# A change to a kernel

A Trainium2 kernel in raw Bass. Each change is traced through the code before it is run; then its result is given, and at the end why.

## The inputs

From the reference program:

~~~python
D_MODEL = 1024
BATCH = 1
SEQ = 1024
DEPTH = 2
DEC_BATCH = 8
DEC_SEQ = 8
PAST_LEN = 2048
PAGE_SIZE = 128
N_EVEN = (DEPTH + 1) // 2
N_ODD = DEPTH // 2
HEAD_DIM = 64
NSA_HEADS = 8
NSA_KV_HEADS = 2
NSA_GROUP = NSA_HEADS // NSA_KV_HEADS
CMP_BLOCK = 64
SEL_BLOCK = CMP_BLOCK
CMP_HIDDEN = 64
SEL_TOPK = 16
NSA_WINDOW = 512
SEL_FORCE = 1.0e4
SSM_HEADS = 8
SSM_HEAD_DIM = 64
SSM_D_INNER = SSM_HEADS * SSM_HEAD_DIM
SSM_GROUPS = 2
SSM_STATE = 128
SSM_CONV = 4
SSM_CHUNK = 128
SSM_CONV_DIM = SSM_D_INNER + 2 * SSM_GROUPS * SSM_STATE
SWA_HEADS = 16
SWA_KV_HEADS = 2
SWA_GROUP = SWA_HEADS // SWA_KV_HEADS
SWA_WINDOW = 128
FFN_HIDDEN = -(-8 * D_MODEL // (3 * 256)) * 256
Q_BLK = 128
RMS_EPS = 1e-6
NSA_WIDTH = NSA_HEADS * HEAD_DIM
NSA_KV_WIDTH = 2 * NSA_KV_HEADS * HEAD_DIM
EVEN_SPLITS = (NSA_WIDTH, NSA_KV_WIDTH, NSA_KV_WIDTH, NSA_KV_WIDTH, 3 * NSA_HEADS, SSM_D_INNER, SSM_CONV_DIM, SSM_HEADS)
EVEN_PROJ = sum(EVEN_SPLITS)
F32 = jnp.float32
~~~

The reference program's inputs, by name, type and shape:

~~~text
x_prompt: float32 [1, 1024, 1024]
x_sample: float32 [8, 8, 1024]
cache_nsa_cmp_kv: float32 [1, 160, 128, 2, 2, 64]
cache_nsa_slc_kv: float32 [1, 160, 128, 2, 2, 64]
state_nsa_win_kv: float32 [1, 8, 512, 2, 2, 64]
state_ssm: float32 [1, 8, 8, 64, 128]
state_ssm_conv: float32 [1, 8, 3, 1024]
state_swa_kv: float32 [1, 8, 128, 2, 2, 64]
page_table: int32 [8, 16]
norm_mix: float32 [2, 1024]
norm_ffn: float32 [2, 1024]
norm_final: float32 [1024]
w_in_even: float32 [1, 1024, 2848]
w_out_even: float32 [1, 1024, 1024]
cmp_pe_k: float32 [1, 64, 64]
cmp_w1_k: float32 [1, 64, 64, 64]
cmp_w2_k: float32 [1, 64, 64]
cmp_pe_v: float32 [1, 64, 64]
cmp_w1_v: float32 [1, 64, 64, 64]
cmp_w2_v: float32 [1, 64, 64]
ssm_conv_w: float32 [1, 4, 1024]
ssm_conv_b: float32 [1, 1024]
ssm_dt_bias: float32 [1, 8]
ssm_a_log: float32 [1, 8]
ssm_d: float32 [1, 8]
ssm_norm: float32 [1, 512]
w_in_odd: float32 [1, 1024, 1280]
w_out_odd: float32 [1, 1024, 1024]
swa_sinks: float32 [1, 16]
w_gate_up: float32 [2, 1024, 5632]
w_down: float32 [2, 2816, 1024]
~~~

## The kernel

This version passes the check below. Parts that the changes do not touch are left out, as marked.

~~~python
from contextlib import ExitStack
import numpy as np
import concourse.bass as bass
from concourse import mybir
F32 = mybir.dt.float32
F32R = mybir.dt.float32r
I32 = mybir.dt.int32
ALU = mybir.AluOpType
ACT = mybir.ActivationFunctionType
AX_X = mybir.AxisListType.X
P = 128
HALF = 64
D_MODEL = 1024
KC = D_MODEL // P
SEQ = 1024
NB = 8
DL = 8
TS = NB * DL
T = SEQ + TS
# ... lines 20 to 25 left out
HD = 64
G = 2
# ... lines 28 to 66 left out
def constants():
# ... lines 68 to 71 left out
    s0, s1 = slopes(G * R0), slopes(G * R1)
# ... lines 73 to 95 left out
    dn = t[:, None, None] - (j % DL)[None, None]
# ... lines 97 to 107 left out
    dn = t[:, None, None] - (j % DL)[None, None]
# ... lines 109 to 135 left out
        self.engine, self.sem, self.n = engine, sem, 0
# ... lines 137 to 140 left out
def build(nc, d, const):
    ctx = ExitStack()
    with ctx:
        def sb(name, shape, dt=F32):
            return ctx.enter_context(nc.sbuf_tensor(name, shape, dt))
        sems = {}
        def sem(name):
            if name not in sems:
                sems[name] = ctx.enter_context(nc.semaphore(name))
            return sems[name]
        x0, h0, kv0, q0, z0, b0, w0 = 0, 8704, 17408, 24536, 28888, 33240, 42160
# ... lines 152 to 164 left out
        arena = sb("arena", [P, ARENA])
        def at(start, *shape, parts=P):
            size = int(np.prod(shape))
            v = arena[0:parts, start:start + size]
            if len(shape) == 2:
                v = v.rearrange("p (a b) -> p a b", a=shape[0])
            if len(shape) == 3:
                v = v.rearrange("p (a b c) -> p a b c", a=shape[0], b=shape[1])
            if len(shape) == 4:
                v = v.rearrange("p (a b c e) -> p a b c e", a=shape[0], b=shape[1], c=shape[2])
            return v
# ... lines 176 to 189 left out
        ident = sb("ident", [P, P])
# ... lines 191 to 208 left out
        small = sb("small", [P, 64])
        ps = ctx.enter_context(nc.psum_tensor("ps", [P, 8, 512], F32))
# ... lines 211 to 318 left out
        CONV_W, CONV_B = 44, 76
# ... lines 320 to 333 left out
        cst = sqr[:].rearrange("p a b -> p (a b)")
# ... lines 335 to 364 left out
        def load(e, name, after=None):
# ... lines 366 to 380 left out
        def setup_dve(dve, E):
# ... lines 382 to 384 left out
            nc.vector.tensor_copy(sinkx.rearrange("p (h t) -> p h t", t=DL),
                                  row24[0:1, 0:16].unsqueeze(2).to_broadcast([1, 16, DL])).then_inc(sem("sinkx_set"), 1)
# ... lines 387 to 473 left out
        def load_pe(pe, E):
            for i in range(NT):
# ... lines 476 to 480 left out
                for c in range(KC):
                    mm = nc.tensor.transpose(ps[:, 2 * (i % 2) + c // 4, (c % 4) * n:(c % 4 + 1) * n],
                                             xin[i % 2][0:n, c * P:(c + 1) * P], ident[0:n, 0:n])
# ... lines 484 to 491 left out
        def load_act(act, E):
            for i in range(NT):
                n = tile_n(i)
                act.wait_ge(sem("x_used"), i + 1)
                nc.scalar.copy(xT[:, 4:8, i * P:i * P + n],
                               ps[:, 2 * (i % 2) + 1, 0:4 * n].rearrange("p (c t) -> p c t", c=4))\
                    .then_inc(sem("x_copied_a"), 1)
        rs_flat = rstd[:].rearrange("p a b -> p (a b)")[:, 0:T]
# ... lines 500 to 507 left out
        def norm_act(act, E, N):
# ... lines 509 to 511 left out
            for s, (a, b) in enumerate(SPLIT):
                i = nc.scalar.activation(rs_flat[:, a:b], ps[:, s, 0:b - a], ACT.Ln, scale=1.0 / N["width"], bias=eps_c[:])
            E.chain(i)
            nc.scalar.activation(rs_flat, rs_flat, ACT.Exp, scale=-0.5).then_inc(sem("norm_rstd"), 1)
            if N["split"]:
                for c in range(N["n"]):
                    act.wait_ge(sem("norm_raw"), E.after("norm_raw") + 1)
                    nc.scalar.copy(h_hi[c][:], h_raw[:, c]).then_inc(sem("norm_hi"), 1)
        def norm_dve(dve, E, N):
            v = nc.vector
            for c in range(1, N["n"], 2):
                dve.wait_ge(sem("norm_sq"), E.after("norm_sq", 2) + 2)
                v.tensor_tensor(N["sq"](c), N["sq"](c), N["sq"](c - 1), ALU.add).then_inc(sem("norm_pair"), 1)
# ... lines 525 to 559 left out
        def token_major_out(E, ns, copy, which, widths, dst):
            unit = 0
            for m, n in enumerate(widths):
                for i in range(NT):
# ... lines 564 to 567 left out
                    else:
                        E.unit_wait(s)
                        copy(dst[0:tile_n(i), i, m * 256:m * 256 + n], ps[0:tile_n(i), 3 * s, 0:n])\
# ... lines 571 to 583 left out
        def proj0_out(E, which, scaled, copy):
            for u, (kind, c) in enumerate(EVEN):
# ... lines 586 to 589 left out
                for j, (a, b) in enumerate(SPLIT):
# ... lines 591 to 593 left out
                    elif kind == "z":
                        i = copy(zT[:, c, a:b], src)
                    elif kind == "dt":
                        i = copy(dtraw[:, a:b], src)
                    else:
                        e = min(b, SEQ)
                        i = copy(xbc[:, c, XPAD + a:XPAD + e], src[:, 0:e - a])
                        if b > SEQ:
                            dst = xbc[:, c, XS0:].rearrange("p (b t) -> p b t", b=NB)[:, :, XPAD:]
                            i = copy(dst, src[:, SEQ - a:].rearrange("p (b t) -> p b t", b=NB))
                i.then_inc(unit_free[which], 1)
        def proj0_act(act, E):
            token_major_out(E, nc.scalar, nc.scalar.copy, 0, KV_WIDTHS, kvt)
            proj0_out(E, 0, nc.scalar.mul, nc.scalar.copy)
# ... lines 608 to 613 left out
        def prep_pe(pe, E):
            loaded(pe, "prep_in")
            for c in range(XC):
                mm = nc.tensor.transpose(ps[:, 0, c * 24:(c + 1) * 24], conv_in[:, c * P:(c + 1) * P], ident[0:24, 0:24])
            mm.then_inc(sem("conv_tr"), 1)
            pe.wait_ge(sem("conv_packed"), 1)
            for c in range(XC):
                mm = nc.tensor.transpose(ps[0:27, 1 + c // 4, (c % 4) * P:(c % 4 + 1) * P], conv_pack[:, c], ident[:])
            mm.then_inc(sem("conv_tr"), 1)
            pe.wait_ge(sem("dt_done"), 1)
            for i in range(NT):
                n = tile_n(i)
                nc.tensor.transpose(ps[0:n, 3, i * 16:i * 16 + 8], hv[4][:, i * P:i * P + n], ident[0:SH, 0:SH])
                mm = nc.tensor.transpose(ps[0:n, 3, i * 16 + 8:i * 16 + 16], acum[:, i * P:i * P + n], ident[0:SH, 0:SH])
            mm.then_inc(sem("dtok_tr"), 1)
        def prep_act(act, E):
# ... lines 630 to 634 left out
            nc.scalar.activation(hv[1], hv[1], ACT.Exp, scale=-1.0).then_inc(sem("exp_dt"), 1)
        def prep_dve(dve, E):
            v, ch = nc.vector, E.chain
            ch(v.tensor_scalar(hv[0], dtraw, head_c[:, 0:1], None, ALU.add))
# ... lines 639 to 649 left out
            ch(v.tensor_scalar(hv[2], hv[1], 2.0, None, ALU.add))
            ch(v.reciprocal(hv[2], hv[2]))
# ... lines 652 to 654 left out
            for k in (13, 11, 9, 7, 5, 3):
                ch(v.scalar_tensor_tensor(out=hv[3], in0=hv[3], scalar=1.0 / k, in1=hv[2], op0=ALU.add, op1=ALU.mult))
            ch(v.scalar_tensor_tensor(out=hv[3], in0=hv[3], scalar=1.0, in1=hv[1], op0=ALU.add, op1=ALU.mult))
            ch(v.scalar_tensor_tensor(out=hv[4], in0=hv[3], scalar=2.0, in1=hv[4], op0=ALU.mult, op1=ALU.add))
            ch(v.tensor_scalar(hv[0], hv[4], head_c[:, 2:3], None, ALU.mult))
            loaded(dve, "prep_in")
            v.tensor_tensor_scan(acum, hv[5], hv[0], 0.0, ALU.mult, ALU.add).then_inc(sem("dt_done"), 1)
# ... lines 662 to 696 left out
        def conv_act(act, E):
            act.wait_ge(sem("conv_stored"), 32)
            for c in range(XC):
                for out, taps in conv_taps(c):
                    i = nc.scalar.activation(out, taps[0], ACT.Identity, scale=cols[:, CONV_W + c:CONV_W + c + 1],
                                             bias=cols[:, CONV_B + c:CONV_B + c + 1])
# ... lines 703 to 706 left out
        def conv_dve(dve, E):
            for c in range(XC):
                dve.wait_ge(sem("conv_first"), c + 1)
                for k in range(1, CONV):
                    w = cols[:, CONV_W + k * XC + c:CONV_W + k * XC + c + 1]
                    for out, taps in conv_taps(c):
                        i = nc.vector.scalar_tensor_tensor(out=out, in0=taps[k], scalar=w, in1=out,
                                                           op0=ALU.mult, op1=ALU.add)
# ... lines 715 to 723 left out
        def ssm_pe(pe, E):
            loaded(pe, "ssm_in")
            for c in range(NT):
# ... lines 727 to 730 left out
                for j in range(4):
                    nc.tensor.transpose(ps[0:n, 0, j * P:(j + 1) * P], xc[:, j, t], ident[:])
                for g in range(G):
                    nc.tensor.transpose(ps[0:n, 1, g * P:(g + 1) * P], xc[:, 4 + g, t], ident[:])
                    nc.tensor.matmul(ps[0:n, 2, g * P:g * P + n], xc[:, 4 + g, t], xc[:, 6 + g, t], start=True, stop=True)
                if c == PT:
                    nc.tensor.matmul(ps[0:TS, 1, 256:264], last_tok, dtok[0:TS, PT, 8:16], start=True, stop=True)
                    for h in range(SH):
                        j = h // 2
                        nc.tensor.matmul(ps[h % 2 * HD:(h % 2 + 1) * HD, 1, 272 + 8 * j:280 + 8 * j],
                                         ident[0:SH, h:h + 1].to_broadcast([SH, HD]),
                                         acum[:, SEQ + DL - 1:T:DL], start=True, stop=True)
                for h in range(SH):
                    mm = nc.tensor.matmul(ps[:, 3 + h // 4, (h % 4) * n:(h % 4 + 1) * n],
                                          ident[0:SH, h:h + 1].to_broadcast([SH, P]), acum[:, t], start=True, stop=True)
# ... lines 746 to 759 left out
                if c == PT - 1:
                    pe.wait_ge(sem("ssm_post_out"), PT)
                    for j in range(4):
                        mm = nc.tensor.transpose(ps[:, 5, j * P:(j + 1) * P], m_st[:, 2 * j:2 * j + 2], ident[:])
# ... lines 764 to 769 left out
            for b in range(NB + 1):
                if b < NB:
                    for j in range(4):
                        mm = nc.tensor.transpose(ps[:, 5 + 2 * (b % 2), j * P:(j + 1) * P], s0_in[:, b, j], ident[:])
# ... lines 774 to 790 left out
        def ssm_dve(dve, E):
            v, ch = nc.vector, E.chain
            loaded(dve, "ssm_in")
            for c in range(NT):
# ... lines 795 to 798 left out
                v.tensor_tensor(m_xdt[0:n], ps[0:n, 0].rearrange("p (h e) -> p h e", h=SH),
                                dtok[0:n, c, 0:8].unsqueeze(2).to_broadcast([n, SH, HD]), ALU.mult)
                if c == PT:
                    v.tensor_tensor(small[0:n, 0:8], ps[0:n, 1, 256:264], dtok[0:n, c, 8:16], ALU.subtract)
                v.tensor_tensor(m_cb[0:n, :, 0:n], ps[0:n, 2, 0:256].rearrange("p (g t) -> p g t", g=G)[:, :, 0:n],
                                (causal if c < PT else causal8).unsqueeze(1).to_broadcast([n, G, n]), ALU.mult)
                for g in range(G):
                    ac = ps[0:n, 3 + g, 0:4 * n].rearrange("p (h t) -> p h t", h=4)
                    dt = dtok[0:n, c, 8 + 4 * g:12 + 4 * g]
                    if c < PT:
                        v.tensor_tensor(small[0:n, 4 * g:4 * g + 4], ac[:, :, n - 1], dt, ALU.subtract)
                    i = v.tensor_tensor(m_seg[0:n, 4 * g:4 * g + 4, 0:n], ac, dt.unsqueeze(2).to_broadcast([n, 4, n]),
# ... lines 811 to 815 left out
                v.tensor_tensor(m_xw[0:n], m_xdt[0:n], small[0:n, 0:8].unsqueeze(2).to_broadcast([n, SH, HD]), ALU.mult)
                if c < PT:
                    ch(v.tensor_copy(small[:, 16:24], m_eac[:, :, n - 1]))
                for g in range(G):
                    e = m_eac[:, 4 * g:4 * g + 4, 0:n]
                    v.tensor_tensor(e, e, xc[:, 6 + g, t].unsqueeze(1).to_broadcast([P, 4, n]), ALU.mult)
                dve.wait_ge(sem("ssm_l"), c + 1)
                for g in range(G):
                    e = m_seg[0:n, 4 * g:4 * g + 4, 0:n]
                    i = v.tensor_tensor(e, e, m_cb[0:n, g, 0:n].unsqueeze(1).to_broadcast([n, 4, n]), ALU.mult)
# ... lines 826 to 831 left out
                else:
                    ch(v.tensor_tensor(m_st[:], m_st[:], small[:, 16:24].unsqueeze(2).to_broadcast([P, SH, HD]), ALU.mult))
                    v.tensor_tensor(m_st[:], m_st[:], ps[:, 5].rearrange("p (h e) -> p h e", h=SH), ALU.add)
                y = m_xdt[:].rearrange("p h e -> p (h e)").rearrange("p (j t) -> p j t", j=4)
                for j in range(4):
                    i = v.scalar_tensor_tensor(out=y[:, j], in0=xc[:, j, t], scalar=d_col[:, j:j + 1],
                                               in1=ps[:, 6, j * P:(j + 1) * P], op0=ALU.mult, op1=ALU.add)
# ... lines 839 to 843 left out
            t = slice(SEQ, T)
            dve.wait_ge(sem("s0t_used"), NB)
            y = m_cb[:].rearrange("p g t -> p (g t)").rearrange("p (j t) -> p j t", j=4)
            for j in range(4):
                i = v.scalar_tensor_tensor(out=y[:, j], in0=xc[:, j, t], scalar=d_col[:, j:j + 1],
                                           in1=ps[:, 6, j * TS:(j + 1) * TS], op0=ALU.mult, op1=ALU.add)
            ch(i)
            v.tensor_tensor(zT[:, :, t], zT[:, :, t], y, ALU.mult)
            for g in range(G):
                i = v.tensor_tensor(m_bd[g], m_bt[0:TS, g].unsqueeze(1).to_broadcast([TS, NB, SN]),
                                    own_seq.unsqueeze(2).to_broadcast([TS, NB, SN]), ALU.mult)
            i.then_inc(sem("bd_ready"), 1)
            for j in range(4):
                dve.wait_ge(sem("s_new_mm"), j + 1)
                for b in range(NB):
                    i = v.scalar_tensor_tensor(out=s0_in[:, b, j], in0=s0_in[:, b, j],
                                               scalar=small[:, 32 + 8 * j + b:33 + 8 * j + b],
                                               in1=ps[:, 2 * (j % 2) + b // 4, (b % 4) * SN:(b % 4 + 1) * SN],
                                               op0=ALU.mult, op1=ALU.add)
                i.then_inc(sem("s_new"), 1)
        def ssm_act(act, E):
            for c in range(NT):
                n = tile_n(c)
                act.wait_ge(sem("ssm_seg"), c + 1)
                if c == PT:
                    nc.scalar.activation(small[:, 32:64], ps[:, 1, 272:304], ACT.Exp)
                nc.scalar.copy(m_bt[0:n], ps[0:n, 1, 0:256].rearrange("p (g e) -> p g e", g=G))
                for g in range(G):
                    i = nc.scalar.activation(m_eac[:, 4 * g:4 * g + 4, 0:n],
                                             ps[:, 3 + g, 0:4 * n].rearrange("p (h t) -> p h t", h=4), ACT.Exp)
                i.then_inc(sem("ssm_act"), 1)
                nc.scalar.activation(small[0:n, 0:8], small[0:n, 0:8], ACT.Exp).then_inc(sem("ssm_de"), 1)
                act.wait_ge(sem("ssm_min"), c + 1)
                nc.scalar.activation(m_seg[0:n, :, 0:n], m_seg[0:n, :, 0:n], ACT.Exp).then_inc(sem("ssm_l"), 1)
            act.wait_ge(sem("ssm_fin_stored"), 16)
            for b in range(NB):
# ... lines 880 to 882 left out
                nc.scalar.copy(s0t, ps[:, 5 + 2 * (b % 2)]).then_inc(sem("s0t_ready"), 1)
# ... lines 884 to 900 left out
        hid_p = small[:, 0:32].rearrange("p (k n) -> p k n", k=2)
        kcp, vcp = cst[:, 0:PCB], cst[:, 128:256]
        cm, cden = cst[:, 256:320], cst[:, 320:384]
# ... lines 904 to 913 left out
        def cmp_pe(pe, E):
# ... lines 915 to 931 left out
            nc.tensor.transpose(ps[:, 3, 0:P], vcp, ident[:]).then_inc(sem("cmp_mm"), 1)
# ... lines 933 to 941 left out
            for i in range(PT):
                mm = nc.tensor.transpose(ps[:, 6 + i // 4, (i % 4) * P:(i % 4 + 1) * P], sc[:, i], ident[:])
            mm.then_inc(sem("cmp_mm"), 1)
        def cmp_act(act, E):
            for kv in range(2):
                act.wait_ge(sem("w1c_used"), kv + 1)
                nc.scalar.activation(hid_p[:, kv], ps[:, kv, 0:PT * G], ACT.Gelu_apprx_tanh, bias=peb[:, kv:kv + 1])\
                    .then_inc(sem("hid_p"), 1)
            act.wait_ge(sem("cmp_s"), 1)
            nc.scalar.activation(sc, sc, ACT.Exp).then_inc(sem("cmp_e"), 1)
        def cmp_dve(dve, E):
# ... lines 953 to 961 left out
            v.tensor_tensor(vbd, ps[:, 3, 0:P].unsqueeze(1).to_broadcast([P, R0, P]), cmp_diag, ALU.mult)
            dve.wait_ge(sem("cmp_mm"), 3)
            for g in range(G):
                s5, b5 = (x.rearrange("p i (r g n) -> p i r g n", r=R0, g=G)[:, :, :, g] for x in (sc, bias_cmp))
                i = v.tensor_tensor(s5, ps[:, 4 + g].rearrange("p (i r n) -> p i r n", i=PT, r=R0), b5, ALU.add)
# ... lines 967 to 970 left out
            v.tensor_tensor(s3, s3, cm.unsqueeze(2).to_broadcast([P, 64, PCB]), ALU.subtract).then_inc(sem("cmp_s"), 1)
            dve.wait_ge(sem("cmp_e"), 1)
            ch(v.tensor_reduce(cden, s3, AX_X, ALU.add))
            ch(v.tensor_scalar(cden, cden, 1e-30, None, ALU.max))
            ch(v.reciprocal(cden, cden))
# ... lines 976 to 979 left out
            v.tensor_tensor(s3, s3, cden.unsqueeze(2).to_broadcast([P, 64, PCB]), ALU.mult).then_inc(sem("cmp_p"), 1)
# ... lines 981 to 983 left out
        kS, kW = at(h0, 1, T)[:, 0], at(h0 + T, 1, T)[:, 0]
        bias_s = at(h0 + 2 * T, G, SEQ)
        bias_w = at(h0 + 2 * T + 2048, G, WIN0 + P)
        sp3 = [at(h0 + 2 * T + 3328 + k * 1024, 1, 1024)[:, 0] for k in range(3)]
# ... lines 988 to 991 left out
        negm, den8, scal = small[:, 0:4], small[:, 8:16], small[:, 16:24]
        loads["bias_in"] = [(bias_s, const["bias_slc"]), (bias_w, const["bias_win"])]
        UNITS = [(r, i, g, br) for r in range(R0) for i in range(PT) for g in range(G) for br in range(2)]
# ... lines 995 to 1004 left out
        def attn_pe(pe, E):
            for k, (dst0, col) in enumerate(((0, 256), (3, 512))):
                for i in range(NT):
                    n = tile_n(i)
                    mm = nc.tensor.transpose(ps[:, dst0 + i // 4, (i % 4) * P:(i % 4) * P + n],
                                             kvt[0:n, i, col:col + P], ident[0:n, 0:n])
# ... lines 1011 to 1013 left out
            n_units = len(UNITS)
            for step in range(n_units + 5):
                if step < n_units:
                    u = step
                    r, i, g, br = UNITS[u]
                    if u >= 2:
                        pe.wait_ge(sem("at_scored"), u - 1)
# ... lines 1021 to 1028 left out
                if 2 <= step < n_units + 2:
                    u = step - 2
                    pe.wait_ge(sem("at_exp"), u + 1)
                    for k in range(first_group[u], first_group[u + 1]):
# ... lines 1033 to 1035 left out
                        for b in range(n):
                            mm = nc.tensor.transpose(ps[:, 4 + k % 2, b * P:(b + 1) * P],
                                                     sp3[u % 3][:, (j + b) * P:(j + b + 1) * P], ident[:])
                        mm.then_inc(sem("at_tr"), 1)
                if 3 <= step < n_units + 3:
# ... lines 1041 to 1056 left out
                if step >= 8 and step % 4 == 0:
                    ri = step // 4 - 2
                    pe.wait_ge(sem("at_o"), ri + 1)
                    nc.tensor.transpose(ps[:, 6 + ri % 2, 384:512], ob[ri % 2].rearrange("p g e -> p (g e)"), ident[:])\
                        .then_inc(sem("at_ot"), 1)
        def copy_groups(e, copy, u, which):
            for k in range(first_group[u], first_group[u + 1]):
                _, j, n = groups[k]
                if k % 2 == which:
                    e.wait_ge(sem("at_tr"), k + 1)
                    if u >= 2:
                        e.wait_ge(sem("at_pv"), u - 1)
                    copy(pt2[u % 2][:, j:j + n], ps[:, 4 + k % 2, 0:n * P].rearrange("p (j t) -> p j t", j=n))\
                        .then_inc(sem(f"at_copied{which}"), 1)
        def attn_dve(dve, E):
            v, ch = nc.vector, E.chain
            dve.wait_ge(sem("kt_tr"), 1)
            v.tensor_copy(kS[:], ps[:, 0:3].rearrange("p b c -> p (b c)")[:, 0:T]).then_inc(sem("kt_s"), 1)
            loaded(dve, "bias_in")
            n_units = len(UNITS)
            def finish(ri):
                r, i = UNITS[4 * ri][:2]
                dve.wait_ge(sem("at_pv"), 4 * ri + 4)
                s = (ri % 2) * 4
                ch(v.reciprocal(scal[:, s:s + 4], den8[:, s:s + 4]))
                gt = gates[:, i].rearrange("p (g r k) -> p g r k", g=G, r=R0)[:, :, r, 1:3]
                s4 = scal[:, s:s + 4].rearrange("p (g k) -> p g k", g=G)
                ch(v.tensor_tensor(s4, s4, gt, ALU.mult))
                o, bank = ob[ri % 2], ps[:, 6 + ri % 2]
                if ri >= 2:
                    dve.wait_ge(sem("at_ot"), ri - 1)
                ch(v.tensor_copy(o, bank[:, 256:384].rearrange("p (g e) -> p g e", g=G)))
                for br in range(2):
                    for g in range(G):
                        k = g * 2 + br
                        ins = v.scalar_tensor_tensor(out=o[:, g], in0=bank[:, k * HD:(k + 1) * HD],
                                                     scalar=scal[:, s + k:s + k + 1], in1=o[:, g],
                                                     op0=ALU.mult, op1=ALU.add)
                    if br == 0:
# ... lines 1096 to 1105 stand in the diff
                    bias = (bias_s, bias_w)[br]
                    dve.wait_ge(sem("at_qk"), u + 1)
                    if u >= 3:
                        dve.wait_ge(sem("at_tr"), first_group[u - 2])
                    if u >= 4:
                        dve.wait_ge(sem("at_exp"), u - 3)
                    v.tensor_tensor_reduce(sp3[u % 3][:, 0:n],
# ... lines 1113 to 1122 stand in the diff
            for g in range(G):
                half = slice(g * HD, (g + 1) * HD)
                v.tensor_copy(qbd[half, :, g * 32:(g + 1) * 32].rearrange("p b (r t) -> p b r t", r=R0),
                              qT[half, :, SEQ:].rearrange("p r (b t) -> p b r t", b=NB))
        def attn_act(act, E):
            act.wait_ge(sem("kt_tr"), 2)
            nc.scalar.copy(kW, ps[:, 3:6].rearrange("p b c -> p (b c)")[:, 0:T]).then_inc(sem("kt_w"), 1)
            n_units = len(UNITS)
            def out(ri):
                r, i = UNITS[4 * ri][:2]
# ... lines 1133 to 1138 stand in the diff
                    act.wait_ge(sem("at_scored"), u + 1)
                    s = (u // 4 % 2) * 4 + u % 4
                    if u % 4 == 0 and u >= 8:
                        act.wait_ge(sem("at_o"), u // 4 - 1)
# ... lines 1143 to 1152 stand in the diff
        ptx, pc = at(h0 + 8192, 3, P, parts=TS), at(h0 + 8576, NB // 2, NCB)
        kts, ktw = at(kv0, NPAGE, P), at(kv0 + 2048, 4, P)
        rw = [at(kv0 + 2560 + s * 1024, 4, 256) for s in range(2)]
        dec_cmp, dec_blk = at(kv0 + 4608, 1, NCB)[:, 0], at(kv0 + 4640, 1, NCB)[:, 0]
        dec_off, dec_new = at(kv0 + 4672, 1, BLK)[:, 0], at(kv0 + 4736, NB // 2, TS)
        over, tok_rows = at(kv0 + 4992, 1, P)[:, 0], at(kv0 + 5120, NB // 2, P, parts=TS)
        pick, dec_win = at(kv0 + 5632, 1, 24)[:, 0], at(kv0 + 5656, 1, WIN0)[:, 0]
        pts, ptw = at(q0, NPAGE, P), at(q0 + 2048, 4, P)
        dw = at(q0 + 2560, 1, WIN0 + TS)[:, 0]
        earlier = at(q0 + 3136, 1, NCB * NCB)[:, 0]
        imp, selb = at(q0 + 4160, NB // 2, NCB), at(after_s, NB // 2, NCB + 1)
        grow = at(after_s + 132, NB // 2, 3)
# ... lines 1165 to 1193 left out
        def dec_pe(pe, E):
# ... lines 1195 to 1214 left out
            for bp in range(NB // 2):
                for b2 in range(2):
# ... lines 1217 to 1219 left out
                    for j in range(5):
                        bank = group(k)
                        k += 1
                        for i in range(4):
                            src = rs[b][:, 4 * j + i, 0:P] if j < 4 else rw[b2][:, i, 0:P]
                            mm = nc.tensor.transpose(bank[:, i * P:(i + 1) * P], src, ident[:])
# ... lines 1226 to 1240 left out
                for j in range(6):
                    bank = group(k)
                    k += 1
                    if j < 5:
                        for i in range(4):
                            src = ds[:, 8 * j + 2 * i:8 * j + 2 * i + 2].rearrange("p a b -> p (a b)") if j < 4 \
                                else dw[:, i * P:(i + 1) * P]
                            mm = nc.tensor.transpose(bank[:, i * P:(i + 1) * P], src, ident[:])
                    else:
                        nc.tensor.transpose(bank[0:TS, 0:P], ds[:, NCB], ident[:])
                        nc.tensor.transpose(bank[0:TS, P:2 * P], dw[:, WIN0:], ident[:])
                        mm = nc.tensor.transpose(bank[0:NCB, 2 * P:3 * P], pc[:, bp], ident[:])
# ... lines 1253 to 1266 left out
        def dec_copies(e, copy, which, kinds, bp, b=None):
            for k, (kind, gp, gb, j) in enumerate(dgroups):
# ... lines 1269 to 1277 left out
                if kind == "k":
                    i = copy(kts[:, 4 * j:4 * j + 4], b4)
                elif kind == "kw":
                    i = copy(ktw, b4)
                elif kind == "p":
                    i = copy(pts[:, 4 * j:4 * j + 4], b4)
                elif kind == "pw":
                    i = copy(ptw, b4)
                else:
                    copy(ptx[:, 0:2], b4[0:TS, 0:2])
                    i = copy(ptx[0:NCB, 2], bank[0:NCB, 2 * P:3 * P])
                i.then_inc(sem(f"dt_cp{which}"), 1)
        def dec_act(act, E):
            act.wait_ge(sem("dt_cs"), 1)
            nc.scalar.activation(pc, pc, ACT.Exp).then_inc(sem("dt_ce"), 1)
            for bp in range(NB // 2):
                dec_copies(act, nc.scalar.copy, 1, ("k", "kw"), bp)
                act.wait_ge(sem("dt_ms"), bp + 1)
                nc.scalar.activation(ds, ds, ACT.Exp, scale=-1.0, bias=small[:, 0:1], accum_out=small[:, 2:3])
                act.wait_ge(sem("dt_mw"), bp + 1)
                nc.scalar.activation(dw, dw, ACT.Exp, bias=small[:, 1:2], accum_out=small[:, 3:4])\
                    .then_inc(sem("dt_e"), 1)
                dec_copies(act, nc.scalar.copy, 1, ("p", "pw", "px"), bp)
        def dec_dve(dve, E):
# ... lines 1302 to 1304 left out
            m4, d4 = small[:, 8:12], small[:, 12:16]
            gp = ra.rearrange("p a b -> p (a b)")[:, 0:96].rearrange("p (b n) -> p b n", b=4)
            ch(v.tensor_tensor(gp, ps[:, 1, 0:96].rearrange("p (b n) -> p b n", b=4),
                               pick.unsqueeze(1).to_broadcast([P, 4, 24]), ALU.mult))
            ch(v.tensor_reduce(grow, gp.rearrange("p b (h k) -> p b k h", k=3), AX_X, ALU.add))
            ch(v.tensor_tensor(pc, ps[:, 0, 0:P].rearrange("p (b n) -> p b n", b=4),
                               dec_cmp.unsqueeze(1).to_broadcast([P, 4, NCB]), ALU.add))
            ch(v.tensor_reduce(m4, pc, AX_X, ALU.max))
            v.tensor_tensor(pc, pc, m4.unsqueeze(2).to_broadcast([P, 4, NCB]), ALU.subtract).then_inc(sem("dt_cs"), 1)
            dve.wait_ge(sem("dt_ce"), 1)
            ch(v.tensor_reduce(d4, pc, AX_X, ALU.add))
            ch(v.reciprocal(d4, d4))
            v.tensor_tensor(pc, pc, d4.unsqueeze(2).to_broadcast([P, 4, NCB]), ALU.mult).then_inc(sem("dt_pc"), 1)
            dve.wait_ge(sem("dt_c"), 2)
            ch(v.tensor_copy(imp, ps[:, 2, 0:P].rearrange("p (b n) -> p b n", b=4)))
            for bp in range(NB // 2):
                other = imp[:, bp].unsqueeze(1).to_broadcast([P, NCB, NCB])
                this = imp[:, bp].unsqueeze(2).to_broadcast([P, NCB, NCB])
# ... lines 1323 to 1325 left out
                ch(v.tensor_tensor(ra, ra, rb, ALU.add))
                ch(v.tensor_reduce(selb[:, bp, 0:NCB], ra, AX_X, ALU.add))
            s = selb[:, :, 0:NCB]
            ch(v.tensor_scalar(s, s, TOPK - 1.5, -NEG, ALU.is_lt, ALU.mult))
            ch(v.tensor_scalar(s, s, NEG, None, ALU.add))
            v.tensor_tensor(s, s, dec_blk.unsqueeze(1).to_broadcast([P, 4, NCB]), ALU.add)
            v.memset(selb[:, :, NCB:], 0.0)
            ch(v.tensor_tensor(pc, pc, grow[:, :, 0:1].to_broadcast([P, 4, NCB]), ALU.mult))
            v.tensor_copy(small[:, 16:17], small[:, 8:9]).then_inc(sem("dt_sel"), 1)
            for bp in range(NB // 2):
                dec_copies(dve, v.tensor_copy, 0, ("k", "kw"), bp)
                dve.wait_ge(sem("dt_qk"), 2 * bp + 2)
                v.tensor_tensor(ds[:, 0:NCB], ps[:, 0:4].rearrange("p a (b c) -> p (a b) c", c=BLK),
                                dec_off.unsqueeze(1).to_broadcast([P, NCB, BLK]), ALU.add)
                v.tensor_tensor(ds[:, NCB], ps[:, 5, 0:TS], dec_new[:, bp], ALU.add)
                v.tensor_tensor(dw[:, 0:WIN0], ps[:, 4], dec_win, ALU.add)
                ch(v.tensor_tensor(dw[:, WIN0:], ps[:, 5, TS:2 * TS], dec_new[:, bp], ALU.add))
                v.tensor_tensor_reduce(ds, ds, selb[:, bp].unsqueeze(2).to_broadcast([P, NCB + 1, BLK]), -1.0, -NEG,
                                       ALU.add, ALU.min, small[:, 0:1]).then_inc(sem("dt_ms"), 1)
                ch(v.tensor_reduce(small[:, 1:2], dw, AX_X, ALU.max))
                v.tensor_scalar(small[:, 1:2], small[:, 1:2], -1.0, None, ALU.mult).then_inc(sem("dt_mw"), 1)
                dve.wait_ge(sem("dt_e"), bp + 1)
                ch(v.reciprocal(small[:, 4:6], small[:, 2:4]))
                ch(v.tensor_tensor(small[:, 4:6], small[:, 4:6], grow[:, bp, 1:3], ALU.mult))
                v.tensor_scalar(ds, ds, small[:, 4:5], None, ALU.mult)
                v.tensor_scalar(dw, dw, small[:, 5:6], None, ALU.mult).then_inc(sem("dt_p"), 1)
# ... lines 1352 to 1368 left out
        def residual_dve(dve, E):
            for u in range(KC):
                E.unit_wait(u % 2)
                for j, (a, b) in enumerate(SPLIT):
                    i = nc.vector.tensor_tensor(xT[:, u, a:b], xT[:, u, a:b], ps[:, 3 * (u % 2) + j, 0:b - a], ALU.add)
# ... lines 1374 to 1421 left out
        def ffn_act(act, E):
            for f, e in FGROUPS:
                for k in range(f, e):
# ... lines 1425 to 1430 left out
                    nc.scalar.copy(a_hi[k - f][:], a_raw[:, k - f]).then_inc(sem("hidden_hi"), 1)
# ... lines 1432 to 1451 left out
                for s in range(2):
                    mm = dense_unit(pe, E, s, range(KC), lambda n: w[:, n, s * P:(s + 1) * P], lambda k: hT[:, k])
                    mm.then_inc(unit_ready[s], 1)
                E.free_panel(unit_ready[1], E.seen[1])
        def proj1_out(E, ns, which, scaled, copy):
            token_major_out(E, ns, copy, which, [256], kvt1)
            for r in range(R1):
                if r % 2 != which:
                    E.pass_unit(r % 2)
                    continue
                E.unit_wait(which)
                for j, (a, b) in enumerate(SPLIT):
# ... lines 1464 to 1477 stand in the diff
                mm = nc.tensor.transpose(ps[:, i // 4, (i % 4) * P:(i % 4) * P + n], kvt1[0:n, i, 0:P], ident[0:n, 0:n])
            mm.then_inc(sem("kt1_tr"), 1)
            pe.wait_ge(sem("kt1"), 1)
            n_units = len(U1)
            for step in range(n_units + 4):
                if step < n_units:
                    r, i2 = U1[step]
                    if step >= 2:
                        pe.wait_ge(sem("sw_scored"), step - 1)
                    for k in range(4):
                        i, g = 2 * i2 + k // 2, k % 2
                        half = slice(g * HD, (g + 1) * HD)
                        o = P if i == 0 else 0
                        c = (k // 2) * 2 * P
                        mm = nc.tensor.matmul(ps[:, 2 * (step % 2) + g, c + o:c + 2 * P],
# ... lines 1493 to 1500 stand in the diff
                        if u:
                            pe.wait_ge(sem(f"sw_copied{ii}"), u)
                        for k in range(4):
                            g, j = k // 2, k % 2
# ... lines 1505 to 1514 stand in the diff
                    if u >= 2:
                        pe.wait_ge(sem("sw_oT"), u - 1)
                    for k in range(4):
                        i, g = 2 * i2 + k // 2, k % 2
                        js = (1,) if i == 0 else (0, 1)
                        for j in js:
                            mm = nc.tensor.matmul(ps[:, 6 + u % 2, k * HD:(k + 1) * HD], pt1[u % 2][:, (k // 2) * 4 + g * 2 + j],
# ... lines 1522 to 1529 stand in the diff
                                                 o1[u % 2][:, 2 * ii:2 * ii + 2].rearrange("p g e -> p (g e)"), ident[:])
                    mm.then_inc(sem("sw_ot"), 1)
        def swa_copy(e, copy, u, ii):
            e.wait_ge(sem("sw_tr"), 2 * u + ii + 1)
            if u >= 2:
                e.wait_ge(sem("sw_pv"), u - 1)
            src = ps[:, 4 + ii].rearrange("p (k t) -> p k t", k=4)
            dst = pt1[u % 2][:, 4 * ii:4 * ii + 4]
            if U1[u][1] == 0 and ii == 0:
                src, dst = src[:, 1::2], dst[:, 1::2]
            copy(dst, src).then_inc(sem(f"sw_copied{ii}"), 1)
        def swa_dve(dve, E):
            v, ch = nc.vector, E.chain
            dve.wait_ge(sem("kt1_tr"), 1)
# ... lines 1544 to 1557 stand in the diff
                    if i2:
                        i = v.tensor_tensor(s4, b4, bias.unsqueeze(2).to_broadcast([P, 2, 2, 2 * P]), ALU.add)
                    else:
                        v.memset(s4[:, :, 0, 0:P], NEG)
                        v.tensor_tensor(s4[:, :, 1], b4[:, :, 1], bias, ALU.add)
# ... lines 1563 to 1613 stand in the diff
        sd1 = at(kv0 + 4352, NB, WIN1 + TS)
        pd1, pn1 = at(z0, NB, P), at(z0 + 1024, NB, P, parts=TS)
        new1 = at(z0 + 2048, NB, TS)
        loads["dec1_in"] = [(raw1, d["state_swa_kv"][0].rearrange("b p a g e -> p b (a g e)")), (buf1, const["swa_buf"])]
        loads["new1_in"] = [(new1, const["swa_new"])]
        def swa_dec_pe(pe, E):
            loaded(pe, "dec1_in")
            for b in range(NB):
                mm = nc.tensor.transpose(ps[:, b // 4, (b % 4) * P:(b % 4 + 1) * P], raw1[:, b, 0:P], ident[:])
            mm.then_inc(sem("sd_mm"), 1)
            pe.wait_ge(sem("sd_k"), 1)
            for b in range(NB):
                nc.tensor.matmul(ps[:, 2 + b // 4, (b % 4) * P:(b % 4 + 1) * P], qbd1[:, b], kb1[:, b], start=True, stop=True)
# ... lines 1627 to 1629 left out
            for b in range(NB):
                nc.tensor.transpose(ps[:, 5 + b // 4, (b % 4) * P:(b % 4 + 1) * P], sd1[:, b, 0:P], ident[:])
                mm = nc.tensor.transpose(ps[0:TS, 7 * (1 - b // 4), (b % 4) * P:(b % 4 + 1) * P], sd1[:, b, P:], ident[:])
# ... lines 1633 to 1640 left out
        def swa_dec_act(act, E):
            act.wait_ge(sem("sd_s"), 1)
            nc.scalar.activation(sd1, sd1, ACT.Exp)
            nc.scalar.activation(small[:, 8:16], small[:, 8:16], ACT.Exp).then_inc(sem("sd_e"), 1)
            act.wait_ge(sem("sd_mm"), 3)
            for k in range(2):
                i = nc.scalar.copy(pn1[:, 4 * k:4 * k + 4], ps[0:TS, 7 * (1 - k)].rearrange("p (b t) -> p b t", b=4))
            i.then_inc(sem("sd_pn"), 1)
        def swa_dec_dve(dve, E):
# ... lines 1650 to 1662 left out
            for k in range(2):
                v.tensor_tensor(sd1[:, 4 * k:4 * k + 4, 0:P], ps[:, 2 + k].rearrange("p (b t) -> p b t", b=4),
                                buf1.unsqueeze(1).to_broadcast([P, 4, P]), ALU.add)
            ch(v.tensor_tensor(sd1[:, :, P:], ps[:, 4].rearrange("p (b t) -> p b t", b=NB), new1, ALU.add))
            m, es, dn = small[:, 0:8], small[:, 8:16], small[:, 16:24]
            ch(v.tensor_reduce(m, sd1, AX_X, ALU.max))
            ch(v.tensor_scalar(m, m, sink_col[:], None, ALU.max))
            v.tensor_scalar(es, m, -1.0, sink_col[:], ALU.mult, ALU.add)
            v.tensor_tensor(sd1, sd1, m.unsqueeze(2).to_broadcast([P, NB, WIN1 + TS]), ALU.subtract)\
                .then_inc(sem("sd_s"), 1)
            dve.wait_ge(sem("sd_e"), 1)
            ch(v.tensor_reduce(dn, sd1, AX_X, ALU.add))
            ch(v.tensor_tensor(dn, dn, es, ALU.add))
            ch(v.reciprocal(dn, dn))
            v.tensor_tensor(sd1, sd1, dn.unsqueeze(2).to_broadcast([P, NB, WIN1 + TS]), ALU.mult).then_inc(sem("sd_p"), 1)
# ... lines 1678 to 1692 left out
        yo = [at(kv0 + s * D_MODEL, D_MODEL, 1)[:, :, 0] for s in range(2)]
        def store_pe(pe, E):
            for i in range(NT):
# ... lines 1696 to 1699 left out
                for c in range(KC):
                    if i == 0:
                        normed(pe, E, c)
                    mm = nc.tensor.transpose(ps[0:n, 2 * (i % 2) + c // 4, (c % 4) * P:(c % 4 + 1) * P],
                                             hT[:, c, toks(i)], ident[:])
                mm.then_inc(sem("y_tr"), 1)
        def store_copy(e, copy, which):
            for i in range(NT):
# ... lines 1708 to 1711 left out
                copy(yo[i % 2][0:n, which * 512:(which + 1) * 512], ps[0:n, 2 * (i % 2) + which])\
# ... lines 1713 to 1752 left out
        def _(act):
            E = Engine(act, nc.scalar, "act")
            body = {"setup": setup_act, "cache": cache_act, "load": load_act, "proj0": proj0_act, "prep": prep_act,
                    "conv": conv_act, "ssm": ssm_act, "cmp": cmp_act, "attn": attn_act, "dec": dec_act,
                    "ffn0": ffn_act, "ffn1": ffn_act, "swa": swa_act, "swa_dec": swa_dec_act,
                    "proj1": lambda e, E: proj1_out(E, nc.scalar, 0, nc.scalar.mul, nc.scalar.copy),
                    "store": lambda e, E: store_copy(e, nc.scalar.copy, 1)}
# ... lines 1760 to 1851 left out
    for name, shape in OUTPUTS:
# ... lines 1853 to 1856 left out
~~~

## The check

Each version is built for the chip and then run in the instruction-level simulator with its race detector on. The run must end, and the outputs must be finite and agree with the reference within bounds. A version can fail by a data race, a semaphore race, a deadlock, NaN or inf, wrong values, a read of memory that it has not written, or a refusal by the build. The simulator fills memory that was never written with NaN and refuses most reads of bytes that still belong to an earlier tile.

## Change 1, to the kernel above

~~~diff
--- before.py
+++ after.py
@@ -1096,10 +1096,15 @@
                         ch(ins)
                 ins.then_inc(sem("at_o"), 1)
             for step in range(n_units + 5):
+                if step >= 7 and step % 4 == 3 and step // 4 - 1 < n_units // 4:
+                    finish(step // 4 - 1)
+                if 2 <= step < n_units + 2:
+                    copy_groups(dve, v.tensor_copy, step - 2, 0)
                 if step < n_units:
                     u = step
                     r, i, g, br = UNITS[u]
                     if i == 0 and g == 0 and br == 0 and r:
+                        dve.wait_ge(sem("at_scored"), u)
                         v.tensor_scalar(bias_s, bias_s, 0.5, None, ALU.mult)
                         ch(v.tensor_scalar(bias_w, bias_w, 0.5, None, ALU.mult))
                     n = key_tiles(u)[1] * P
@@ -1113,10 +1118,6 @@
                                            ps[:, 2 * (u % 2):2 * (u % 2) + 2].rearrange("p b c -> p (b c)")[:, 0:n],
                                            bias[:, g, bias.shape[2] - n:], -1.0, -NEG, ALU.add, ALU.min,
                                            negm[:, u % 4:u % 4 + 1]).then_inc(sem("at_scored"), 1)
-                if 2 <= step < n_units + 2:
-                    copy_groups(dve, v.tensor_copy, step - 2, 0)
-                if step >= 7 and step % 4 == 3 and step // 4 - 1 < n_units // 4:
-                    finish(step // 4 - 1)
             v.tensor_copy(knew[:, 0], kS[:, SEQ:])
             ch(v.tensor_copy(knew[:, 1], kW[:, SEQ:]))
             ch(v.memset(qbd[:], 0.0))
@@ -1133,6 +1134,10 @@
                 act.wait_ge(sem("at_ot"), ri + 1)
                 nc.scalar.copy(oN[:, r, toks(i)], ps[:, 6 + ri % 2, 384:512]).then_inc(sem("at_oT"), 1)
             for step in range(n_units + 5):
+                if step >= 9 and step % 4 == 1:
+                    out(step // 4 - 2)
+                if 2 <= step < n_units + 2:
+                    copy_groups(act, nc.scalar.copy, step - 2, 1)
                 if step < n_units:
                     u = step
                     n = key_tiles(u)[1] * P
@@ -1143,10 +1148,6 @@
                     nc.scalar.activation(sp3[u % 3][:, 0:n], sp3[u % 3][:, 0:n], ACT.Exp, scale=-1.0,
                                          bias=negm[:, u % 4:u % 4 + 1], accum_out=den8[:, s:s + 1])\
                         .then_inc(sem("at_exp"), 1)
-                if 2 <= step < n_units + 2:
-                    copy_groups(act, nc.scalar.copy, step - 2, 1)
-                if step >= 9 and step % 4 == 1:
-                    out(step // 4 - 2)
             out(n_units // 4 - 1)
         rs_places = [at(h0, NPAGE, 256), at(h0 + 4096, NPAGE, 256), at(free_b + 2112, NPAGE, 256), at(free_b + 6208, NPAGE, 256)]
         rs = [rs_places[(b + 3) % 4] for b in range(NB)]
@@ -1464,14 +1465,13 @@
                     i = scaled(qT1[:, r, a:b], ps[:, 3 * which + j, 0:b - a], HD ** -0.5)
                 i.then_inc(unit_free[which], 1)
         bias1 = at(z0, R1 * G, 2 * P)
-        s1 = [at(kv0 + 2304 + k * 1024, 4, 2 * P) for k in range(2)]
+        s1 = [at(s, 4, 2 * P) for s in (kv0 + 2304, kv0 + 3328, q0 + T + 2176)]
         pt1 = [at(kv0 + 4352 + k * 1024, 8, P) for k in range(2)]
         o1 = [at(kv0 + 6400 + k * 256, 4, HD) for k in range(2)]
         loads["bias1_in"] = [(bias1, const["bias_swa"])]
         U1 = [(r, i2) for r in range(R1) for i2 in range(PT // 2)]
-        neg1 = [small[:, 16 * k:16 * k + 4] for k in range(2)]
-        sink1 = [small[:, 16 * k + 4:16 * k + 8] for k in range(2)]
-        den1 = [small[:, 16 * k + 8:16 * k + 12] for k in range(2)]
+        neg1 = [small[:, 16 * k:16 * k + 4] for k in range(3)]
+        sink1 = [small[:, 16 * k + 4:16 * k + 8] for k in range(3)]
         def swa_pe(pe, E):
             for i in range(NT):
                 n = tile_n(i)
@@ -1493,8 +1493,8 @@
                                               qT1[half, r, toks(i)], kT1[half, (i - 1) * P + o:(i + 1) * P],
                                               start=True, stop=True)
                     mm.then_inc(sem("sw_qk"), 1)
-                if 1 <= step < n_units + 1:
-                    u = step - 1
+                if 2 <= step < n_units + 2:
+                    u = step - 2
                     r, i2 = U1[u]
                     pe.wait_ge(sem("sw_exp"), u + 1)
                     for ii in range(2):
@@ -1505,10 +1505,10 @@
                             if i2 == 0 and ii == 0 and j == 0:
                                 continue
                             mm = nc.tensor.transpose(ps[:, 4 + ii, k * P:(k + 1) * P],
-                                                     s1[u % 2][:, 2 * g + ii, j * P:(j + 1) * P], ident[:])
+                                                     s1[u % 3][:, 2 * g + ii, j * P:(j + 1) * P], ident[:])
                         mm.then_inc(sem("sw_tr"), 1)
-                if 2 <= step < n_units + 2:
-                    u = step - 2
+                if 3 <= step < n_units + 3:
+                    u = step - 3
                     r, i2 = U1[u]
                     for ii in range(2):
                         pe.wait_ge(sem(f"sw_copied{ii}"), u + 1)
@@ -1522,8 +1522,8 @@
                                                   kvt1[:, i - 1 + j, P + g * HD:P + (g + 1) * HD],
                                                   start=j == js[0], stop=j == 1)
                     mm.then_inc(sem("sw_pv"), 1)
-                if 3 <= step < n_units + 3:
-                    u = step - 3
+                if 4 <= step:
+                    u = step - 4
                     pe.wait_ge(sem("sw_o"), u + 1)
                     for ii in range(2):
                         mm = nc.tensor.transpose(ps[:, 6 + u % 2, 256 + ii * P:256 + (ii + 1) * P],
@@ -1544,14 +1544,29 @@
             v.tensor_copy(kT1, ps[:, 0:3].rearrange("p b c -> p (b c)")[:, 0:T]).then_inc(sem("kt1"), 1)
             loaded(dve, "bias1_in")
             n_units = len(U1)
-            for step in range(n_units + 3):
+            for step in range(n_units + 4):
+                if 4 <= step:
+                    u = step - 4
+                    dve.wait_ge(sem("sw_pv"), u + 1)
+                    dve.wait_ge(sem("sw_den"), u + 1)
+                    dn = den6[u % 6]
+                    ch(v.tensor_tensor(dn[:, 0:4], dn[:, 0:4], dn[:, 4:8], ALU.add))
+                    ch(v.reciprocal(dn[:, 0:4], dn[:, 0:4]))
+                    if u >= 2:
+                        dve.wait_ge(sem("sw_ot"), u - 1)
+                    v.tensor_tensor(o1[u % 2].rearrange("p (i g) e -> p i g e", i=2),
+                                    ps[:, 6 + u % 2, 0:256].rearrange("p (i g e) -> p i g e", i=2, g=G),
+                                    dn[:, 0:4].rearrange("p (g i) -> p i g", g=G).unsqueeze(3)
+                                    .to_broadcast([P, 2, 2, HD]), ALU.mult).then_inc(sem("sw_o"), 1)
+                if 3 <= step < n_units + 3:
+                    swa_copy(dve, v.tensor_copy, step - 3, 0)
                 if step < n_units:
                     u = step
                     r, i2 = U1[u]
-                    s, bk = s1[u % 2], ps[:, 2 * (u % 2):2 * (u % 2) + 2]
+                    s, bk = s1[u % 3], ps[:, 2 * (u % 2):2 * (u % 2) + 2]
                     dve.wait_ge(sem("sw_qk"), u + 1)
-                    if u >= 2:
-                        dve.wait_ge(sem("sw_tr"), 2 * u - 2)
+                    if u >= 3:
+                        dve.wait_ge(sem("sw_tr"), 2 * u - 4)
                     bias = bias1[:, 2 * r:2 * r + 2]
                     s4 = s.rearrange("p (g i) c -> p g i c", g=2)
                     b4 = bk.rearrange("p g (i c) -> p g i c", i=2)
@@ -1563,51 +1578,36 @@
                         i = v.tensor_tensor(s4[:, :, 0, P:], b4[:, :, 0, P:], bias[:, :, P:], ALU.add)
                     i.then_inc(sem("sw_scored"), 1)
                     dve.wait_ge(sem("sw_scored"), u + 1)
-                    ng, sk = neg1[u % 2], sink1[u % 2]
+                    ng, sk = neg1[u % 3], sink1[u % 3]
                     ch(v.tensor_reduce(ng, s, AX_X, ALU.max))
                     sr = sinks[:, r].unsqueeze(2).to_broadcast([P, 2, 2])
                     g4 = ng.rearrange("p (g i) -> p g i", g=2)
                     ch(v.tensor_tensor(g4, g4, sr, ALU.max))
                     v.tensor_tensor(sk.rearrange("p (g i) -> p g i", g=2), sr, g4, ALU.subtract)
                     v.tensor_scalar(ng, ng, -1.0, None, ALU.mult).then_inc(sem("sw_m"), 1)
-                if 1 <= step < n_units + 1:
-                    swa_copy(dve, v.tensor_copy, step - 1, 0)
-                if 3 <= step < n_units + 3:
-                    u = step - 3
-                    dve.wait_ge(sem("sw_pv"), u + 1)
-                    dve.wait_ge(sem("sw_den"), u + 1)
-                    dn = den3[u % 3]
-                    ch(v.tensor_tensor(dn[:, 0:4], dn[:, 0:4], dn[:, 4:8], ALU.add))
-                    ch(v.reciprocal(dn[:, 0:4], dn[:, 0:4]))
-                    if u >= 2:
-                        dve.wait_ge(sem("sw_ot"), u - 1)
-                    v.tensor_tensor(o1[u % 2].rearrange("p (i g) e -> p i g e", i=2),
-                                    ps[:, 6 + u % 2, 0:256].rearrange("p (i g e) -> p i g e", i=2, g=G),
-                                    dn[:, 0:4].rearrange("p (g i) -> p i g", g=G).unsqueeze(3)
-                                    .to_broadcast([P, 2, 2, HD]), ALU.mult).then_inc(sem("sw_o"), 1)
-        den3 = [cst[:, 8 * k:8 * k + 8] for k in range(3)]
+        den6 = [cst[:, 8 * k:8 * k + 8] for k in range(6)]
         def swa_act(act, E):
             n_units = len(U1)
-            for step in range(n_units + 4):
-                if step < n_units:
-                    u = step
-                    act.wait_ge(sem("sw_m"), u + 1)
-                    if u >= 3:
-                        act.wait_ge(sem("sw_o"), u - 2)
-                    dn = den3[u % 3]
-                    nc.scalar.activation(dn[:, 4:8], sink1[u % 2], ACT.Exp).then_inc(sem("sw_den"), 1)
-                    for k in range(4):
-                        i = nc.scalar.activation(s1[u % 2][:, k], s1[u % 2][:, k], ACT.Exp,
-                                                 bias=neg1[u % 2][:, k:k + 1], accum_out=dn[:, k:k + 1])
-                    i.then_inc(sem("sw_exp"), 1)
-                if 1 <= step < n_units + 1:
-                    swa_copy(act, nc.scalar.copy, step - 1, 1)
-                if 4 <= step:
-                    u = step - 4
+            for step in range(n_units + 5):
+                if 3 <= step < n_units + 3:
+                    swa_copy(act, nc.scalar.copy, step - 3, 1)
+                if 5 <= step:
+                    u = step - 5
                     r, i2 = U1[u]
                     act.wait_ge(sem("sw_ot"), u + 1)
                     nc.scalar.copy(oT1[:, r, 256 * i2:256 * (i2 + 1)], ps[:, 6 + u % 2, 256:512])\
                         .then_inc(sem("sw_oT"), 1)
+                if step < n_units:
+                    u = step
+                    act.wait_ge(sem("sw_m"), u + 1)
+                    if u >= 6:
+                        act.wait_ge(sem("sw_o"), u - 5)
+                    dn = den6[u % 6]
+                    nc.scalar.activation(dn[:, 4:8], sink1[u % 3], ACT.Exp).then_inc(sem("sw_den"), 1)
+                    for k in range(4):
+                        i = nc.scalar.activation(s1[u % 3][:, k], s1[u % 3][:, k], ACT.Exp,
+                                                 bias=neg1[u % 3][:, k:k + 1], accum_out=dn[:, k:k + 1])
+                    i.then_inc(sem("sw_exp"), 1)
         raw1 = at(q0 + T, NB, 256)
         buf1 = at(q0 + T + 2048, 1, WIN1)[:, 0]
         qbd1, kb1 = at(kv0 + 2304, NB, P), at(kv0 + 3328, NB, P)
~~~

### Trace

1. Hunks in order.
 - attn_dve: `finish` and `copy_groups(dve, ...)` move ahead of the scoring of the step. A wait `dve.wait_ge(sem("at_scored"), u)` is added before bias_s and bias_w are halved. Buffers sp3, negm, pt2, ob, scal; banks 0-7.
 - attn_act: `out` and `copy_groups(act, ...)` move ahead of the Exp.
 - Buffers: s1 gets a third slot at q0+T+2176. neg1 and sink1 get three slots in small. den1 goes.
 - swa_pe: transposes at lag 2, PV at lag 3, output transposes at lag 4; s1 is indexed by u%3.
 - swa_dve: finish at lag 4, copy at lag 3, both before scoring; the slot wait becomes `2 * u - 4` from u=3; den3 becomes den6.
 - swa_act: copy at lag 3, oT at lag 5, Exp last; the den wait becomes `u - 5` from u=6.

2. Attention, does the new DVE order deadlock? UNITS has 4*8*2*2 = 128 entries. DVE step 2 begins with copies of unit 0, waiting `at_tr`. PE step 2 first issues QK 2 (at_scored 1, from DVE step 0), then transposes unit 0 after at_exp 1. ACT gives that at its step 0, from at_scored 1. No edge leads back to DVE step 2's scoring. For a unit of more than two groups, PE may need copies of earlier groups (lines 1033-1035 are left out); DVE and ACT make those copies at the head of the same step, so the reorder brings them forward.

3. Middle trip, step 11. DVE runs `finish(1)`, waiting at_pv 8. PV of unit 7 is at PE step 10 and needs the copy of unit 7, made at ACT step 9. `finish(1)` has ri<2, so no at_ot wait; finish(2) at step 15 waits at_ot 1, from PE step 8. PE step 12 waits at_o 2, given at DVE step 11. ACT step 13 runs `out(1)`, waiting at_ot 2 from PE step 12. Every edge goes to an earlier step, or to an earlier place in the same one.

4. ACT Exp at u=12 waits `at_o` >= 2, from DVE step 11, whose `finish(1)` needs PE step 10 and Exp 8. That is not Exp 12. Closed.

5. Last attention trips: DVE copies unit 127 at step 129 and runs finish(31) at step 131, inside range(133). PE's transpose ri=31 is at step 132. ACT's `out(30)` is at step 129, then `out(n_units // 4 - 1)` follows. Counts agree.

6. What order was lost? at_o and at_copied0 no longer imply the scoring of the same step. PE's QK bank reuse waits `at_scored` explicitly. ACT's Exp waits `at_scored` explicitly. The sp3 write waits at_tr of unit u-3, and negm[u%4] waits at_exp u-3. The halving of bias_s overwrites what scoring u-1 reads; formerly copies stood between, and now the previous scoring can be the direct neighbour. The Trainium skill's VectorE page warns that the drain between operations does not make data visible. The added wait at u=32, 64, 96 demands exactly the u increments already issued by the same queue, so it is met and single-valued. Closed by that wait.

7. Do the moved DVE neighbours share bytes? Copies write pt2 from banks 4-5; finish ends on ob from banks 6-7; scoring writes sp3 and negm from banks 0-3. They are disjoint. On ACT the copy writes pt2 and `out` writes oN, against sp3 and den8 for Exp; also disjoint.

8. SWA space. U1 runs over r and four i2; R1 = 8 follows from 16 heads over two KV heads, so 32 units. q0+T+2176 = 24536+1088+2176 = 27800, length 1024, end 28824. z0 = 28888, so bias1 is not touched. raw1 is q0+T to +2048, and buf1 of 128 columns ends at +2176, exactly where the new slot starts. A load of dec1_in during SWA would not meet it. The lines that place qT1, kT1 and oT1 are left out; raw1 starting at q0+T suits a kT1 of T columns at q0, but the printed lines do not settle it.

9. small: slots 16k..16k+8 for k=2 reach column 40 of 64. swa_dec_dve later writes columns 0-24; DVE's last SWA trip waits sw_den 32 and sw_pv 32, and sw_pv 32 follows all Exps. den6 takes cst columns 0-48 inside sqr; Exp writes columns 0-4 of the slot by `accum_out` and 4-8 by the sink activation before DVE reads. It is named after swa_dve but before any call, so the name resolves.

10. SWA slot reuse. At u=3 DVE waits sw_tr 2: both transposes of unit 0, hence slot 0 is free. At u=4 the value is 4, units 0-1; the general value 2(u-2) covers units through u-3. PE transposed u-3 only after sw_exp u-2, so neg1[u%3] and sink1[u%3] are read out as well. den6 at u=6 waits sw_o 1, finish of unit 0. Closed.

11. SWA deadlock, step 10. PE: QK 10 (sw_scored 9, DVE step 8); transposes of unit 8 (sw_exp 9, ACT step 8; sw_copied 8, copies of unit 7 at DVE and ACT step 10); PV 7 (sw_copied 8; sw_oT 6, oT of unit 5 at ACT step 10); output transpose 6 (sw_o 7, DVE step 10). DVE step 10: finish 6 needs sw_pv 7 from PE step 9 and sw_ot 5 from PE step 8; copy 7 needs sw_tr from PE step 9; scoring 10 needs QK 10, issued first. ACT step 10: copy 7, then oT 5 with sw_ot 6 from PE step 9, then Exp 10 with sw_o 5 (DVE step 8) and sw_m 11 (DVE step 10). No cycle.

12. First and last SWA trips: PE transposes unit 0 at step 2, and DVE and ACT copy it at step 3. PE's output transpose 31 is at step 35 of range(36). DVE finish 31 is at step 35 of range(36). ACT oT 31 is at step 36 of range(37). Unit 0 has i2 == 0: `src[:, 1::2]` is unchanged, and the masked parts of s1[2] are set by memset before the reduce, as unit 8 (slot 2, i2 0) needs.

13. PSUM in SWA. Banks 4-5: transposes wait sw_copied u. Bank 6+u%2: PV u waits oT of u-2, itself after finish u-2; the output transpose of u waits finish u. pt1[u%2] waits sw_pv u-1, o1[u%2] waits sw_ot u-1. The Trainium skill's PSUM page makes any two engines in one bank and quadrant an error, and each handover here carries a wait on the producing instruction.

14. Into swa_dec: kb1 and qbd1 lie over s1[0] and s1[1]; DVE has by then waited sw_pv 32, so PE's reads are over. PE's first writes to banks 0-1 follow its sw_o 32 wait, after all scoring reads. Bank 7 is written after the exp handshake with ACT, whose queue has oT 31 earlier.

15. Weighing: no fault follows from the printed lines. The riskiest new access is the write of s1[2]; its reuse is closed by `dve.wait_ge(sem("sw_tr"), 2 * u - 4)`, and its extent by the 27800-28824 sum. The remaining doubt is an unprinted tenant of that range or of cst columns 24-48. The forecast is a pass.

Verdict before the run: it passes the check (chance of passing: 87 in 100).

### Result

The version passed the check.

## Why change 1 passed

A near version failed with a data race:

~~~text
RaceCondition: Single-core race (core 0)
WRITE(arena) without proper synchronization with prior op READ(arena) which is DVE instruction #532, but this WRITE is only synchronized with DVE instructions through #531.
Prior Instruction I-19804 : DVE TENSOR_TENSOR_REDUCE_ADD_MIN wait:S[at_exp]>=28 out=[dt.float32@arena_set+15232:[[48304, 128], [1, 640]], dt.float32@small_set+3:[[64, 128], [1, 1]]] in=[dt.float32@ps_set+1024:[[4096, 128], [1, 640]], dt.float32@arena_set+13568:[[48304, 128], [1, 640]], 1000000000000000000000000000000, -1] isa_opcode=174 verify=True op_name=TENSOR_TENSOR_REDUCE_ADD_MIN rd1_en=True subdim=0 shape=CustomDveShape.TTSS imm2=0.0 row=1 perf_max=0 stateful=False 
[cut]
~~~

From that version to this one:

~~~diff
--- before.py
+++ after.py
@@ -1105,4 +1105,5 @@
                     r, i, g, br = UNITS[u]
                     if i == 0 and g == 0 and br == 0 and r:
+                        dve.wait_ge(sem("at_scored"), u)
                         v.tensor_scalar(bias_s, bias_s, 0.5, None, ALU.mult)
                         ch(v.tensor_scalar(bias_w, bias_w, 0.5, None, ALU.mult))
~~~

The place that could most easily break is the halving of `bias_s` and `bias_w` when `r` changes, first at u=32, because the previous unit's scoring on the same DVE queue, unit 31 with br=1, may still be reading `bias_w`. Before the change, step 31 scored unit 31 and then ran `finish(6)`, whose `ch(...)` calls came after the scoring; the chain likely ordered it (its body is left out). The change puts `finish` before the scoring. At step 32 there is no finish, and the copies of unit 30 wait only for `at_tr` of unit 30 and for `at_pv` 29, neither of which shows that scoring 31 is complete. The added `dve.wait_ge(sem("at_scored"), u)` demands 32 increments, the last from scoring 31.

The near version lacks only that line. Its prior instruction reads arena+13568, 640 wide: `bias_w` at 8704+2176+2048 = 12928, plus 640 for g=1. Output 15232 is sp3[1], the column is negm 3, and `at_exp` 28 is u-3, so u=31. The message does not name the WRITE; the only printed write to `bias_w` in `attn_dve` is its halving, and the repair makes DVE wait just before it.

The deciding rule comes from the message: the checker wants a completed wait or an explicit drain even between two DVE instructions, where one writes bytes that the other reads or writes. The VectorE page measures the same-engine hazard for read-after-write; for this write after read no chip run shows it.

The trace in hindsight. The forecast was right. Step 6 decided it: it found the halving against scoring u-1 and closed it with the added wait. Its "The halving of bias_s overwrites what scoring u-1 reads" names the wrong buffer: unit u-1 has br=1 and reads `bias_w`, as the message shows, while `bias_s` is last read by unit u-2. Its description of the lost order is false in part: "formerly copies stood between, and now the previous scoring can be the direct neighbour". Formerly `finish(6)` with its chained operations also stood there and likely gave the order. Now the copies of unit 30 precede the halving at u=32, assuming that it has an even-numbered group (the group table is left out). The range 27800 to 28824 recounts correctly. Step 2 rested on left-out group lines, step 8 on unprinted placements, step 14 on left-out waits of `swa_dec`. The pass settles, for the simulator, the doubt about tenants of the third s1 slot and the cst columns.

To carry over. When work is moved ahead of an instruction in a software-pipelined loop, list which waits used to follow that instruction, and check that any in-place rewrite of its operands, even on the same VectorE queue, still comes behind a wait that shows it complete or an explicit drain.
